# A change to a kernel

A Trainium2 kernel in raw Bass. Each change is traced through the code before it is run; then its result is given, and at the end why.

## The inputs

From the reference program:

~~~python
D_MODEL = 1024
BATCH = 1
SEQ = 512
DEPTH = 1
N_MIXERS = 4
QBLOCK = 128
NORM_EPS = 1e-6
NEG_BIG = -1e30
F32 = jnp.float32
DA_HEADS = 8
DA_HEAD_DIM = 64
DA_IN_WIDTH = 3 * DA_HEADS * 2 * DA_HEAD_DIM
NSA_HEADS = 16
NSA_KV_GROUPS = 2
NSA_HEAD_DIM = 64
NSA_QBLOCK = 64
CMP_BLOCK = 32
CMP_STRIDE = 16
CMP_HIDDEN = 256
SEL_BLOCK = 64
N_SELECT = 8
WINDOW = 512
NSA_IN_WIDTH = NSA_HEADS * NSA_HEAD_DIM + 6 * NSA_KV_GROUPS * NSA_HEAD_DIM + 3 * NSA_HEADS
GDN_HEADS = 8
GDN_HEAD_DIM = 128
GDN_CHUNK = 64
GDN_IN_WIDTH = 4 * GDN_HEADS * GDN_HEAD_DIM + 2 * GDN_HEADS
CONV_WIDTH = 4
LRU_WIDTH = D_MODEL
LRU_BLOCKS = 4
LRU_C = 8.0
N_GROUPS = 4
EXPERTS_PER_GROUP = 4
N_EXPERTS = N_GROUPS * EXPERTS_PER_GROUP
TOP_K_IN_GROUP = 2
D_EXPERT = 512
DEPTH_2 = 2
CHUNK = 64
HEAD_DIM = 64
ROPE_THETA = 10000.0
EPS = 1e-6
NEG = -1e30
A_HEADS = 8
IDX_HEADS = 4
IDX_DIM = 64
IDX_TOPK_MAX = 256
B_HEADS = 8
B_PAST_CHUNKS = 8
B_REL_CLIP = 256
C_HEADS = 8
D_HEADS = 8
D_KV_HEADS = 2
def setup_inputs(seed=0):
    out = dict(first_inputs(seed))
    for name, value in second_inputs(seed + 1).items():
        if name != "x":
            out[name + "_2"] = value
    return out
def setup_inputs(seed=0):
    import zlib
    import numpy as np
    out = dict(_drawn_inputs(seed))
    spreads = {}
    factors = {'da_q_norm': 3.175,
     'da_k_norm': 2.86,
     'da_lambda_k2': 5.115,
     'moe_b_group': 3.511,
     'moe_b_router': 16.874,
     'idx_k_ln_b_2': 45.192,
     'sinks_2': 37.552,
     'ffn_conv_b_2': 8.668,
     'norm_ffn': 3.338,
     'norm_mix_g_2': 3.858,
     'idx_k_ln_g_2': 8.0,
     'rel_bias_2': 4.61}
    for name, (base, spread) in spreads.items():
        noise = np.random.default_rng([zlib.crc32(name.encode()), seed]).standard_normal(out[name].shape)
        drawn = base * np.exp(spread * noise) if base else spread * noise
        out[name] = jnp.asarray(drawn.astype(out[name].dtype))
    for name, factor in factors.items():
        out[name] = (out[name] * factor).astype(out[name].dtype)
    return out
~~~

## The kernel

This version passes the check below. Parts that the changes do not touch are left out, as marked.

~~~python
from contextlib import ExitStack
import numpy as np
import concourse.bass as bass
from concourse import mybir
F32 = mybir.dt.float32
F32R = mybir.dt.float32r
I32 = mybir.dt.int32
U32 = mybir.dt.uint32
ALU = mybir.AluOpType
ACT = mybir.ActivationFunctionType
AX_X = mybir.AxisListType.X
P = 128
T = 512
D = 1024
DC = D // P
TT = T // P
# ... lines 17 to 97 left out
def emit_wait(eng, sem, value):
    if isinstance(value, int) and value <= 0:
        return
    eng.wait_ge(sem, value)
# ... lines 102 to 109 left out
class Stage(ExitStack):
# ... lines 111 to 113 left out
    def sem(self, name):
        s = self.nc.alloc_semaphore(f"{self.name}_{name}")
        self.sems.append(s)
        return s
    def dma_sem(self, name):
        return self.nc.alloc_semaphore(f"{self.name}_{name}")
    def __exit__(self, *exc):
        if exc[0] is None:
            nums = sorted(s.num for s in self.sems)
            first = 0
            for n in range(1, len(nums) + 1):
                if n == len(nums) or nums[n] != nums[n - 1] + 1:
                    self.nc.gpsimd.sem_clear(range(nums[first], nums[n - 1] + 1))
                    first = n
# ... lines 128 to 130 left out
class Chip:
    def __init__(self, nc, ctx, a):
        self.nc, self.ctx, self.a = nc, ctx, a
        def sb(name, shape, dt=F32):
            return ctx.enter_context(nc.sbuf_tensor(name, shape, dt))
        self.ps = ctx.enter_context(nc.psum_tensor("ps", [P, 8, 512], F32))
# ... lines 137 to 144 left out
    def product(self, out, w, x, start, stop):
        (wh, wl), (xh, xl) = w, x
        mm = self.nc.tensor.matmul
        mm(out, wh, xh, start=start, stop=False)
        mm(out, wh, xl, start=False, stop=False)
        return mm(out, wl, xh, start=False, stop=stop)
# ... lines 151 to 153 left out
    def p(self, name, i=0, n=None):
        x, y = PARAMS[name]
        return self.param[:, x + i:(y if n is None else x + i + n)]
    def bank(self, i):
        return self.ps[:, i, :]
class Place:
    def __init__(self, nc, at, prefix=""):
        self.nc, self.at, self.prefix = nc, (at + 31) // 32 * 32, prefix
    def __call__(self, name, shape, dt=F32):
        n = 4
        for x in shape[1:]:
            n *= x
        t = self.nc.alloc_sbuf_tensor_at(self.prefix + name, shape, dt, offset=self.at)
        self.at += (n + 31) // 32 * 32
        return t
class Ring:
# ... lines 170 to 172 left out
        self.high = [place(f"{name}_wh{s}", [P, DC, P], F32R) for s in range(3)]
        self.low = [place(f"{name}_wl{s}", [P, DC, P], F32R) for s in range(3)]
        self.landed, self.rounded, self.split, self.used = (
            [st.sem(f"{n}{s}") for s in range(3)] for n in ("landed", "rounded", "split", "used"))
    def load(self, sp, i):
        s, n = i % 3, i // 3
        src = self.jobs[i]
        emit_wait(sp, self.split[s], n)
        sp.dma_start(self.slab[s][:, 0:src.shape[1], :], src).then_inc(self.landed[s], 16)
    def round(self, act, i):
        if i >= len(self.jobs):
            return
        s, n = i % 3, i // 3
        k = self.jobs[i].shape[1]
        act.wait_ge(self.landed[s], 16 * n + 16)
        emit_wait(act, self.used[s], n)
        self.c.nc.scalar.copy(self.high[s][:, 0:k, :], self.slab[s][:, 0:k, :]).then_inc(self.rounded[s], 1)
    def rest(self, pool, i):
        if i >= len(self.jobs):
            return
        s, n = i % 3, i // 3
        k = self.jobs[i].shape[1]
        pool.wait_ge(self.rounded[s], n + 1)
        self.c.nc.gpsimd.tensor_tensor(self.low[s][:, 0:k, :], self.slab[s][:, 0:k, :],
                                       self.high[s][:, 0:k, :].bitcast(F32), ALU.subtract).then_inc(self.split[s], 1)
# ... lines 198 to 206 left out
    def parts(self, pe, i):
        s = i % 3
        pe.wait_ge(self.split[s], i // 3 + 1)
        return self.high[s], self.low[s]
    def done(self, mm, i):
        mm.then_inc(self.used[i % 3], 1)
    def wait_used(self, eng, i):
        eng.wait_ge(self.used[i % 3], i // 3 + 1)
class Norms:
    def __init__(self, c, st, place):
        self.c = c
        self.rs, self.ssum, self.col = place("rs", [P, T]), place("ssum", [P, T]), place("rscol", [P, TT])
# ... lines 219 to 225 left out
    def low(self, dve, k, m, gain):
# ... lines 227 to 238 left out
    def high(self, act, k, m, gain):
# ... lines 240 to 242 left out
    def square(self, act, k, m, sqt):
        self.have(act, k, m)
        if m:
            emit_wait(act, self.summed, 7 * k + max(m - 2, 0))
        else:
            emit_wait(act, self.inverted, k)
# ... lines 249 to 260 left out
    def columns(self, pe, k):
        pe.wait_ge(self.inverted, k + 1)
        for tt in range(TT):
            mm = self.c.nc.tensor.matmul(self.c.ps[:, 7, 8 * tt:8 * tt + 1], self.rs[0:1, P * tt:P * tt + P],
                                         self.c.k("ones")[0:1, 0:1], start=True, stop=True)
        mm.then_inc(self.spread, 1)
    def keep_columns(self, dve, nth):
        dve.wait_ge(self.spread, nth + 1)
        self.c.nc.vector.tensor_copy(self.col[:, :], self.c.ps[:, 7, 0:8 * TT:8]).then_inc(self.col_ok, 1)
# ... lines 270 to 273 left out
ROPE, DIRECT = ("dsa", "sink"), ("rel", "forget")
FIRST = {"rel": 4, "dsa": 0, "forget": 0, "sink": 4}
class Pairs:
    def __init__(self, c, st, name, kinds, ring, j0, o0, norms, k, buf, biases, nth, select=None):
        self.c, self.kinds, self.ring, self.j0, self.o0, self.norms, self.k = c, kinds, ring, j0, o0, norms, k
# ... lines 279 to 299 stand in the diff
    def keys(kind, qt):
        return (128 * max(qt - 1, 0) if kind == "sink" else 0), 128 * (qt + 1)
    def score_bank(self, kind, qt, s):
        k0, k1 = self.keys(kind, qt)
        ps = self.c.ps
# ... lines 305 to 323 left out
    def load_bias(self, sp, r):
# ... lines 325 to 327 left out
        emit_wait(sp, self.shifted, 8 * r)
# ... lines 329 to 336 left out
    def swap(self, sp, job):
        for r in range(4, 8):
            for i in self.parts(r)[:2]:
                if self.job(r, i) + 6 != job:
                    continue
                raw, swapped = self.buf["raw"], self.buf["swapped"]
                have, swap = ((self.q_raw, self.q_swap), (self.k_raw, self.k_swap))[i]
                sp.wait_ge(have, r - 3)
                emit_wait(sp, self.q_half2, r - 3 if i else r - 4)
                emit_wait(sp, self.k_half2, self.kv(r) - 4)
                for at in range(0, P, 32):
# ... lines 348 to 357 stand in the diff
    def gpsimd(self, pool):
        c, nc, ring, buf = self.c, self.c.nc, self.ring, self.buf
        def mask(r):
            kind, btile = self.kind(r), buf["btile"]
            if kind == "rel":
                pool.wait_ge(self.b_in, 16 * r + 16)
                for s in range(2):
                    d = btile[:, s, T - P:T]
                    nc.gpsimd.tensor_tensor(d, d, c.k("cmask"), ALU.add).then_inc(self.b_ok, 1)
            elif kind == "forget":
                pool.wait_ge(self.b_in, 64 * r + 64)
                for s in range(2):
                    for qt in range(TT):
                        d = btile[:, s, OFF[qt] + P * qt:OFF[qt] + P * qt + P]
                        nc.gpsimd.tensor_tensor(d, d, c.k("cband")[:, T - P:T], ALU.add).then_inc(self.b_ok, 1)
        def turn(r, i):
            swap, half2, ready = ((self.q_swap, self.q_half2, self.q_ok), (self.k_swap, self.k_half2, self.k_ok))[i]
            pool.wait_ge(swap, 64 * (r - 3))
            pool.wait_ge(ready, self.kv(r) if i else r)
# ... lines 377 to 390 stand in the diff
        o = (buf["o_high"], buf["o_low"])
        last = self.chunk(7)
        early = [i for i in range(DC) if i != last]
# ... lines 394 to 401 left out
        def turn(r, kind, g):
            for j in range(TT):
                if g:
                    pe.wait_ge(self.copied, 8 * (r - 1) + j + 1)
                for qt in range(j, min(TT, j + 2) if kind == "sink" else TT):
                    k0, _ = self.keys(kind, qt)
                    at = OFF[qt] + P * j - k0
# ... lines 409 to 415 stand in the diff
                    for g in range(2):
                        rows = slice(HD * g, HD * g + HD)
                        mm = nc.tensor.matmul(c.ps[rows, 7, P * j:T], v[:, j, rows], probT[:, g, j, P * j:T],
# ... lines 419 to 424 stand in the diff
                            rows = slice(HD * g, HD * g + HD)
                            mm = nc.tensor.matmul(c.ps[rows, 7, P * qt:P * qt + P], v[:, j, rows],
                                                  probT[:, g, j, P * qt:P * qt + P], start=(j == max(qt - 1, 0)),
                                                  stop=(j == qt))
            mm.then_inc(self.pv_done, 1)
# ... lines 430 to 439 stand in the diff
        for r in range(9):
# ... lines 441 to 449 stand in the diff
                if r == 1 and before_scores:
                    before_scores(pe)
                pe.wait_ge(self.q_ok, r)
                pe.wait_ge(self.k_ok, self.kv(r))
                scores(ka, ORDER if ka == "sink" else ORDER[:4])
            if go and r > 1:
                project(r, 0)
            if not go:
                pe.wait_ge(self.o_ok, 7)
# ... lines 459 to 464 left out
            if kv:
                project(r, 1)
            if not go:
                fill(1, early, True)
            if r == 0 and after_k:
                after_k(pe)
# ... lines 471 to 489 stand in the diff
        def finish(m, rest):
            pe.wait_ge(self.o_ok, 8)
            mm = ring.multiply(pe, self.o0 + m, c.bank(4 + m), o, [(j, j) for j in rest], False, True)
            ring.done(mm, self.o0 + m)
# ... lines 494 to 499 stand in the diff
        c, nc, ring, buf = self.c, self.c.nc, self.ring, self.buf
# ... lines 501 to 510 left out
        def copy_turned(r, kind, g):
            for j in range(TT):
                hi = min(T, P * (j + 2)) if kind == "sink" else T
                act.wait_ge(self.turned, 8 * (r - 1) + 4 * g + j + 1)
                nc.scalar.copy(probT[:, g, j, P * j:hi], c.ps[:, j, P * j:hi]).then_inc(self.copied, 1)
        def raw_out(r, i):
            ring.wait_used(act, self.job(r, i))
# ... lines 518 to 523 stand in the diff
            rope, kv = go and self.kind(r) in ROPE, go and not self.shared(r)
            if attend:
                exps(r, ka, ORDER if ka == "sink" else ORDER[:4])
            if rope:
# ... lines 528 to 533 stand in the diff
                ring.round(act, self.job(r, 0) + 3)
            if rope and kv:
# ... lines 536 to 538 left out
            if kv:
                ring.round(act, self.job(r, 1) + 3)
# ... lines 541 to 552 stand in the diff
    def vector(self, dve, after_q=None, after_k=None, last=None):
        c, nc, ring, buf, rs, col = self.c, self.c.nc, self.ring, self.buf, self.norms.rs, self.norms.col
        nmax, total, inv, esink, sink_u = (buf[n] for n in ("nmax", "total", "inv", "esink", "sink_u"))
        qT, kT, v, tmp, tmp2 = (buf[n] for n in ("qT", "kT", "v", "tmp", "tmp2"))
        def shift(r, kind, tiles, at):
            for t, (qt, s) in enumerate(tiles):
                i = COL[qt, s]
                dve.wait_ge(self.scored, 6 * (r - 1) + (6 if kind == "sink" else SCORED_AT[at + t]))
# ... lines 561 to 576 left out
        def direct(r, i):
            ring.wait_used(dve, self.job(r, i))
            emit_wait(dve, self.scored, 6 * r)
            dst = (qT, kT)[i]
            nc.vector.scalar_tensor_tensor(out=dst[:, :], in0=c.bank(4 + i), scalar=QK_SCALE if i == 0 else 1.0,
                                           in1=rs[:, :], op0=ALU.mult, op1=ALU.mult)\
              .then_inc((self.q_ok, self.k_ok)[i], 1)
        def rotated(r, i):
# ... lines 585 to 588 left out
            dve.wait_ge(self.rope_ok, 2)
            nc.vector.scalar_tensor_tensor(out=tmp[:, i, :], in0=c.bank(4 + i), scalar=QK_SCALE if i == 0 else 1.0,
                                           in1=buf["cosr"][:, :], op0=ALU.mult, op1=ALU.mult).then_inc(half, 1)
            dve.wait_ge(half, r - 3)
# ... lines 593 to 602 stand in the diff
                if ka == "dsa":
                    dve.wait_ge(self.select.marked, 6)
                if ka == "sink":
                    s0 = PARAMS["sinks"][0] + 2 * (r - 5)
                    pair = c.param[:, s0:s0 + 2]
                    nc.vector.tensor_copy(sink_u[:, :, 0], pair).then_inc(self.sink_ok, 1)
                    nc.vector.tensor_scalar(sink_u[:, :, 1], pair, -1.0, None, ALU.mult).then_inc(self.sink_ok, 1)
                    dve.wait_ge(self.sink_ok, 2 * (r - 4))
# ... lines 611 to 616 left out
                if go and not rope:
                    direct(r, 0)
                normalise(r, ka, ORDER[4:], 1)
            elif go and not rope:
                direct(r, 0)
# ... lines 622 to 628 stand in the diff
                self.select.top_keys(dve, r - 1, 0)
            if go and not rope:
# ... lines 631 to 633 left out
            if rope:
                rotated(r, 0)
                if kv:
# ... lines 637 to 647 stand in the diff
            if attend:
                dve.wait_ge(self.o_high, r)
                at = self.chunk(r - 1)
                nc.vector.tensor_tensor(buf["o_low"][:, at, :], c.bank(7), buf["o_high"][:, at, :].bitcast(F32),
                                        ALU.subtract).then_inc(self.o_ok, 1)
# ... lines 653 to 656 left out
class Back:
    def __init__(self, c, ring, j0, pieces, norms, k, gain, sqt, src, banks, done=None, base=0,
                 taps=None):
        self.c, self.ring, self.j0, self.pieces, self.norms, self.k = c, ring, j0, pieces, norms, k
        self.gain, self.sqt, self.src, self.banks, self.done, self.base = gain, sqt, src, banks, done, base
        self.taps = taps
    def job(self, m, a):
        return self.j0 + self.pieces * m + a
    def bank(self, m):
        return self.c.bank(self.banks[m % 3])
# ... lines 667 to 680 left out
    def vector(self, dve):
        for m in range(DC):
            self.ring.wait_used(dve, self.job(m, self.pieces - 1))
# ... lines 684 to 701 left out
class Up:
    def __init__(self, c, ring, layer, j0, norms, k, buf, sems):
        self.c, self.ring, self.layer, self.j0, self.norms, self.k, self.buf = c, ring, layer, j0, norms, k, buf
        self.evac, self.based, self.tap1, self.tap0, self.gated, self.multiplied, self.out_high, self.done = sems
        self.cw, self.cb = PARAMS["convw"][0] + layer * 2 * FC * 3, PARAMS["convb"][0] + layer * 2 * FC
    def weight(self, j, v, tap):
        at = self.cw + (j + v * FC) * 3 + tap
        return self.c.param[:, at:at + 1]
    def nth(self, j, v):
        return 2 * (FC * self.layer + j) + v
    def tensor(self, pe):
        c, ring = self.c, self.ring
# ... lines 714 to 730 left out
    def sum(self, j, v):
        return self.buf["acc"][:, 2 if v else j % 2, :]
    def scalar(self, act):
        c, nc, ring, hid = self.c, self.c.nc, self.ring, self.buf["hid_high"]
# ... lines 735 to 754 left out
    def vector(self, dve):
        c, nc, buf, ring, rs = self.c, self.c.nc, self.buf, self.ring, self.norms.rs
        dve.wait_ge(self.norms.inverted, self.k + 1)
        for j in range(FC):
# ... lines 759 to 775 left out
            dve.wait_ge(self.tap0, self.nth(j, 1) + 1)
            emit_wait(dve, self.done, jj - 1)
# ... lines 778 to 780 left out
            nc.vector.tensor_tensor(buf["hid_low"][:, j, :], c.bank(4 + j % 2), buf["hid_high"][:, j, :].bitcast(F32),
                                    ALU.subtract).then_inc(self.done, 1)
class Select:
    def __init__(self, c, st, ring, j0, norms, buf):
        self.c, self.ring, self.j0, self.norms, self.buf = c, ring, j0, norms, buf
        (self.w_in, self.w_high, self.w_ok, self.weighed) = (
            st.sem(f"sel_{n}") for n in ("w_in", "w_high", "w_ok", "weighed"))
    def begin(self, st, buf):
        self.buf.update(buf)
        (self.evac, self.meaned, self.step, self.sq, self.varred, self.rooted, self.rotated, self.ready, self.scored,
         self.reluded, self.accd, self.kready, self.logged, self.turned, self.taken, self.centred, self.wi_ok,
         self.half, self.scaled, self.marked) = (
             st.sem(f"sel_{n}") for n in (
# ... lines 794 to 798 left out
        c, ring, x, buf = self.c, self.ring, self.norms.x, self.buf
# ... lines 800 to 810 left out
    def tensor_weigh(self, pe):
        c, x, buf = self.c, self.norms.x, self.buf
        pe.wait_ge(self.w_ok, 1)
        for j in range(DC):
            mm = c.product(c.ps[0:4, 3, :], (buf["wwh"][:, j, :], buf["wwl"][:, j, :]),
                           (x[0][:, j, :], x[1][:, j, :]), j == 0, j == DC - 1)
# ... lines 817 to 823 stand in the diff
                                     c.k("ident")[0:4, 0:4])
        mm.then_inc(self.turned, 1)
        for m, i in enumerate((1, 2)):
            nc.tensor.matmul(c.bank(i), c.k("rot"), raw[:, i, :], start=True, stop=True).then_inc(self.rotated, 1)
        pe.wait_ge(self.norms.col_ok, 1)
# ... lines 829 to 839 left out
    def tensor_scores(self, pe):
        c, fin = self.c, self.buf["fin"]
        pe.wait_ge(self.ready, 3)
        pe.wait_ge(self.wi_ok, 1)
        for t, qt in enumerate((1, 2, 3)):
            for h in range(4):
# ... lines 846 to 848 left out
                c.nc.tensor.matmul(c.ps[:, h, 0:P * (qt + 1)], fin[hd, 1 + h // 2, P * qt:P * qt + P],
                                   fin[hd, 0, 0:P * (qt + 1)], start=True, stop=True).then_inc(self.scored, 1)
# ... lines 851 to 853 left out
        buf = self.buf
# ... lines 855 to 857 left out
        buf = self.buf
# ... lines 859 to 862 left out
        buf = self.buf
# ... lines 864 to 866 left out
        c, nc, buf = self.c, self.c.nc, self.buf
# ... lines 868 to 872 left out
        c, nc, buf = self.c, self.c.nc, self.buf
# ... lines 874 to 881 left out
        c, nc, buf, rs, ring = self.c, self.c.nc, self.buf, self.norms.rs, self.ring
# ... lines 883 to 885 left out
            nc.vector.tensor_tensor(buf["sraw"][:, i, :], c.bank(i), rs[:, :], ALU.mult).then_inc(self.evac, 1)
        dve.wait_ge(self.weighed, 1)
        nc.vector.tensor_tensor(buf["wiT"][0:4, :], c.ps[0:4, 3, :], rs[0:4, :], ALU.mult).then_inc(self.evac, 1)
    def vector_after_q(self, dve):
        c, nc, buf = self.c, self.c.nc, self.buf
        raw, tmp, fin, wi = (buf[n] for n in ("sraw", "stmp", "fin", "wi"))
# ... lines 892 to 903 left out
    def vector_after_k(self, dve):
        c, nc, buf = self.c, self.c.nc, self.buf
        raw, tmp, tmp2, fin = (buf[n] for n in ("sraw", "stmp", "stmp2", "fin"))
# ... lines 907 to 918 left out
    def vector_scores(self, dve):
        c, nc, buf = self.c, self.c.nc, self.buf
        wi, rel, selb = buf["wi"], buf["rel"], buf["selb"]
# ... lines 922 to 944 left out
        nc, buf = self.c.nc, self.buf
# ... lines 946 to 954 left out
        for _ in range(share):
# ... lines 956 to 962 left out
class Gate:
    def __init__(self, c, st, norms, buf):
        self.c, self.norms, self.buf = c, norms, buf
# ... lines 966 to 968 left out
    def load(self, sp):
        sp.dma_start(self.buf["wf"][:, :, :], self.c.a["w_forget"]).then_inc(self.w_in, 16)
# ... lines 971 to 975 left out
        buf = self.buf
# ... lines 977 to 979 left out
        buf = self.buf
# ... lines 981 to 984 left out
        c, buf, x = self.c, self.buf, self.norms.x
# ... lines 986 to 991 left out
    def scalar(self, act):
        c, nc, buf = self.c, self.c.nc, self.buf
        ab, e = buf["g_ab"], buf["g_e"]
# ... lines 995 to 1000 left out
    def vector(self, dve, k):
        c, nc, buf = self.c, self.c.nc, self.buf
        x, low, ab, one, cum = (buf[n] for n in ("g_x", "g_low", "g_ab", "g_one", "g_cum"))
# ... lines 1004 to 1021 left out
    def load(self, sp, g):
        sp.dma_start(self.c.h[:, 2 * g:2 * g + 2, :], self.c.a["xT"][:, 2 * g:2 * g + 2, :]).then_inc(self.landed[g], 16)
# ... lines 1024 to 1030 left out
        self.c, self.ring, self.norms, self.buf = c, ring, norms, buf
        self.o0 = 24
# ... lines 1033 to 1042 left out
    def job(self, r, i):
        return 3 * r + i
    def score_bank(self, qt, s):
        n, ps = P * (qt + 1), self.c.ps
# ... lines 1047 to 1071 left out
        c, nc, ring, buf, x = self.c, self.c.nc, self.ring, self.buf, self.norms.x
# ... lines 1073 to 1095 left out
        def project(r, i, ready=None):
            mm = ring.multiply(pe, self.job(r, i), c.bank(4 + i), x, [(j, j) for j in range(DC)], True, True, ready)
            ring.done(mm, self.job(r, i))
# ... lines 1099 to 1108 left out
        def turn_v(r):
            pe.wait_ge(self.v_copied, r + 1)
            for j in range(TT):
                mm = nc.tensor.transpose(c.ps[:, 6, P * j:P * j + P], vT[:, P * j:P * j + P], c.k("ident"))
            mm.then_inc(self.v_turned, 1)
# ... lines 1114 to 1173 left out
        c, nc, ring, buf = self.c, self.c.nc, self.ring, self.buf
# ... lines 1175 to 1230 left out
        c, nc, buf = self.c, self.c.nc, self.buf
# ... lines 1232 to 1240 left out
        nc, buf = self.c.nc, self.buf
# ... lines 1242 to 1248 left out
        c, nc, ring, buf, rs, col = self.c, self.c.nc, self.ring, self.buf, self.norms.rs, self.norms.col
# ... lines 1250 to 1338 left out
        self.c, self.ring, self.norms, self.buf, self.experts = c, ring, norms, buf, experts
        self.j0 = 24
# ... lines 1341 to 1344 left out
    def bank(self, m):
        return self.c.bank(4 + m % 3)
    def store(self, sp):
        sp.wait_ge(self.rowed, 8)
        for tt in range(TT):
# ... lines 1350 to 1354 left out
        c, nc, ring, buf = self.c, self.c.nc, self.ring, self.buf
        xw, wr = buf["xw"], buf["wr"]
        def chunk(i, rows=True):
            pe.wait_ge(self.whole_ok, i + 1)
            nc.tensor.matmul(c.ps[0:20, 2, :], wr[:, i, :], xw[:, i, :], start=(i == 0), stop=(i == DC - 1))\
              .then_inc(self.logits, 1)
            if rows:
                turn(i)
# ... lines 1363 to 1378 left out
        chunk(7, rows=False)
        pe.wait_ge(self.norms.summed, 14)
        for tt in range(TT):
# ... lines 1382 to 1385 left out
        for tt in range(TT):
# ... lines 1387 to 1391 left out
        c, nc, ring, buf, norms = self.c, self.c.nc, self.ring, self.buf, self.norms
# ... lines 1393 to 1426 left out
        self.c, self.out, self.buf, self.listed = c, out, buf, listed
# ... lines 1428 to 1431 left out
    def load(self, sp):
        c, a, buf = self.c, self.c.a, self.buf
        sp.dma_start(buf["wr"][:, :, :], a["w_route"]).then_inc(self.out.w_in, 16)
        sp.dma_start(buf["rec"][:, :, :, :], a["rec"]).then_inc(self.rec_in, 16)
        sp.dma_start(c.slots[:, 24, :], a["empty"][0:P, :]).then_inc(self.rec_in, 16)
# ... lines 1437 to 1441 left out
        c, buf = self.c, self.buf
# ... lines 1443 to 1459 left out
        nc, buf = self.c.nc, self.buf
# ... lines 1461 to 1464 left out
        c, nc, buf = self.c, self.c.nc, self.buf
# ... lines 1466 to 1469 left out
        first = c.k("first")
# ... lines 1471 to 1522 left out
        for tt in range(TT):
# ... lines 1524 to 1547 left out
        c, nc, buf = self.c, self.c.nc, self.buf
# ... lines 1549 to 1551 left out
        for tt in range(TT):
            nc.vector.tensor_scalar(C[:, tt, :], c.k("iota"), dst[:, tt:tt + 1], None, ALU.is_equal)\
                .then_inc(self.found2, 1)
        for tt in range(TT):
# ... lines 1556 to 1559 left out
        c, nc, buf = self.c, self.c.nc, self.buf
# ... lines 1561 to 1575 left out
        self.c, self.buf, self.route, self.ring, self.ring_job = c, buf, route, ring, ring_job
# ... lines 1577 to 1591 left out
    def last(self, eng):
        return eng.value_load(self.c.tiles[0:1, 24:25], min_val=PAIRS // P - 1, max_val=MAX_TILES - 1)
    def nth(self, i, k, end=False):
# ... lines 1595 to 1597 left out
    def buffer(self, i, k, end=False):
        return (k if isinstance(i, int) and i == 0 else (k - 8 if end else k) + 2) % RING
    def parted(self, i, k, end=False):
# ... lines 1601 to 1605 left out
    def rest(self, dve, i, k, end=False):
        b = self.buffer(i, k, end)
        dve.wait_ge(self.rounded, self.nth(i, k, end) + 1)
        self.c.nc.vector.tensor_tensor(self.buf["wl"][b][:, :], self.piece(k), self.buf["wh"][b][:, :].bitcast(F32),
                                       ALU.subtract).then_inc(self.split, 1)
    def round(self, act, i, k, end=False):
        if k % 2 == 0:
            act.wait_ge(self.w_in[k // 2], 16 * i + (0 if k >= 8 else 16))
        emit_wait(act, self.used, self.nth(i, k, end) - RING + 1)
        self.c.nc.scalar.copy(self.buf["wh"][self.buffer(i, k, end)][:, :], self.piece(k)).then_inc(self.rounded, 1)
# ... lines 1616 to 1622 left out
    def load(self, sp, i, first, before, expert=None):
        a, slabs = self.c.a, self.slabs
        e = expert
        if e is None:
            e = sp.value_load(self.c.tiles[0:1, bass.ds(i, 1)], min_val=0, max_val=N_EXP - 1)
        x = first // 4
        src = a[("w_gate", "w_up", "w_down")[x]]
        for k in (first, first + 2):
            if before is not None:
                for j in (k, k + 1):
                    wait_apart(sp, *self.parted(before, j), self.passed_sp)
            n = slabs["gud"[x]].shape[1] // 2
            at = slice(n * (k - first) // 2, n * (k - first) // 2 + n)
            rows = src[e:e + 1, :, at] if isinstance(e, int) else src[bass.ds(e, 1), :, at]
            sp.dma_start(slabs["gud"[x]][:, at, :], rows.rearrange("a p k m -> (a p) k m")).then_inc(self.w_in[k // 2], 16)
# ... lines 1638 to 1647 left out
        repeat(sp, self.count(sp), body, peel=2)
# ... lines 1649 to 1654 left out
        for tt in range(TT):
# ... lines 1656 to 1662 left out
        c, nc, buf = self.c, self.c.nc, self.buf
# ... lines 1664 to 1707 left out
        c, nc, buf = self.c, self.c.nc, self.buf
        xT, hT, hh, xg, high, low = (buf[n] for n in ("xT", "hT", "hh", "xg", "wh", "wl"))
# ... lines 1710 to 1731 left out
        def down(i, at, end=False):
# ... lines 1733 to 1769 left out
        down(n, n, end=True)
        pe.wait_ge(self.hot, 2 * TT)
        for some in (range(5), range(5, DC)):
# ... lines 1773 to 1785 left out
                    mm = nc.tensor.matmul(c.ps[:, DEALT[m], P * tt:P * tt + P], buf["sum"][0][:, tt, P * m:P * m + P],
                                          c.k("ident"), start=False, stop=(tt == TT - 1))
# ... lines 1788 to 1792 left out
        c, nc, buf = self.c, self.c.nc, self.buf
# ... lines 1794 to 1851 left out
        c, nc, buf = self.c, self.c.nc, self.buf
# ... lines 1853 to 1900 left out
            nc.vector.tensor_tensor(buf["sum"][0][:, tt, :], buf["sum"][0][:, tt, :], buf["sum"][1][:, tt, :], ALU.add)\
# ... lines 1902 to 1911 left out
def first_half(c, ring, at, mem, after, select):
    nc, a = c.nc, c.a
    with Stage(nc, "one") as st:
        norms = FirstNorms(c, st, Place(nc, mem["norms"], "one_"))
        base = mem["free"]
        buf = {}
        p = Place(nc, base, "one_")
        for n, shape, dt in (("o_high", [P, DC, T], F32R), ("o_low", [P, DC, T], F32R), ("qT", [P, T], F32),
                             ("kT", [P, T], F32), ("vT", [P, T], F32), ("v", [P, TT, P], F32),
                             ("raw", [P, 2, T], F32), ("tmp", [P, 2, T], F32), ("prob", [P, 2, PW], F32),
                             ("probT", [P, TT, T], F32), ("btile", [P, 2, T], F32), ("oraw", [P, T], F32),
                             ("osq", [P, T], F32)):
# ... lines 1924 to 1927 left out
        high, low = [], []
# ... lines 1929 to 1981 left out
        with nc.Block("one") as block:
            @block.sync
            def _(sp):
# ... lines 1985 to 2012 left out
            def _(pool):
# ... lines 2014 to 2021 left out
            def _(pe):
# ... lines 2023 to 2029 left out
            def _(act):
# ... lines 2031 to 2057 left out
            def _(dve):
# ... lines 2059 to 2084 left out
def second_half(c, ring, at, mem, norms, select):
    nc, a = c.nc, c.a
    with Stage(nc, "two") as st:
        sem = st.sem
        wf, base = mem["wf"], mem["free"]
        ab = {}
        p = Place(nc, base)
        for n, shape, dt in (("o_high", [P, DC, T], F32R), ("o_low", [P, DC, T], F32R), ("qT", [P, T], F32),
# ... lines 2093 to 2096 left out
                             ("nmax", [P, 8], F32), ("total", [P, 8], F32), ("inv", [P, 8], F32),
                             ("esink", [P, 8], F32), ("sink_u", [P, 2, 2], F32), ("sqt", [P, 2, T], F32)):
# ... lines 2099 to 2107 stand in the diff
        for n in ("g_x", "g_ab", "g_e", "g_one", "g_cum", "g_low"):
            ab[n] = p(n, [8, T])
        ab.update(wf)
        fb = {}
        p = Place(nc, base)
# ... lines 2113 to 2118 left out
        scaled, out_sem = sem("scaled"), sem("out")
        up_sems = [sem(n) for n in ("evac", "based", "tap1", "tap0", "gated", "multiplied", "out_high", "done")]
        done, taps = up_sems[-1], up_sems[3]
# ... lines 2122 to 2126 left out
        att = [Pairs(c, st, "even", ("rel", "dsa"), ring, at["a0"], at["o0"], norms, 0, ab, rel_bias, 0,
                     select=select),
# ... lines 2129 to 2135 left out
        with nc.Block("two") as block:
            @block.sync
            def _(sp):
# ... lines 2139 to 2154 left out
            def _(pool):
# ... lines 2156 to 2165 left out
            def _(pe):
# ... lines 2167 to 2181 left out
            def _(act):
# ... lines 2183 to 2197 left out
            def _(dve):
# ... lines 2199 to 2215 left out
def build(nc, a):
    with ExitStack() as ctx:
# ... lines 2218 to 2223 left out
        keep.at = mem["x"] + 2 * 4 * DC * T
        def chunks(w, n):
# ... lines 2226 to 2231 stand in the diff
            return [w[j, :, v] for j in range(FC) for v in range(2)]
# ... lines 2233 to 2241 stand in the diff
            jobs += more
        with Stage(nc, "weights") as st:
            ring = Ring(c, st, keep, "ring", jobs)
            mem["free"] = keep.at
            norms = Norms(c, st, Place(nc, mem["norms"], "two_"))
            select = Select(c, st, ring, at["idx"], norms, mem["ww"])
# ... lines 2248 to 2250 left out
def pack(inputs):
# ... lines 2252 to 2254 left out
    def fm(w):
        k, m = w.shape
        return np.ascontiguousarray(w.reshape(k // P, P, m // P, P).transpose(2, 1, 0, 3))
    def mv(w):
        k, m = w.shape
# ... lines 2260 to 2265 stand in the diff
    def put(name, value):
        x, y = PARAMS[name]
# ... lines 2268 to 2286 left out
    we, wo = i["even_w_in_2"][0], i["odd_w_in_2"][0]
    ki = we[:, 1792:1856]
    ug = i["ffn_w_up_2"]
    out = {
        "xT": np.ascontiguousarray(i["x"][0].T.reshape(DC, P, T).transpose(1, 0, 2)),
        "params": par, "consts": consts, "alibi": alibi, "rec": rec, "empty": empty,
        "relE": np.ascontiguousarray(i["rel_bias_2"][0][:, np.clip(511 - np.arange(640), -256, 256) + 256]),
        "w_da": qkv(wd[:, 0:1024], wd[:, 1024:2048], wd[:, 2048:3072]),
        "w_da_out": fm(i["da_w_out"][0]),
        "w_route": mv(np.concatenate([i["moe_w_group"][0], i["moe_w_router"][0]], axis=1)),
# ... lines 2297 to 2308 stand in the diff
    }
    for layer in range(2):
        f = fm(ug[layer])
        out[f"w_ff_up{layer}"] = np.ascontiguousarray(np.stack([f[:FC], f[FC:]], axis=2))
# ... lines 2313 to 2331 left out
~~~

## The check

Each version is built for the chip and then run in the instruction-level simulator with its race detector on. The run must end, and the outputs must be finite and agree with the reference within bounds. A version can fail by a data race, a semaphore race, a deadlock, NaN or inf, wrong values, a read of memory that it has not written, or a refusal by the build. The simulator fills memory that was never written with NaN and refuses most reads of bytes that still belong to an earlier tile.

## Change 1, to the kernel above

~~~diff
--- before.py
+++ after.py
@@ -279,21 +279,27 @@
         self.buf, self.biases, self.nth, self.select = buf, biases, nth, select
         names = ("b_in", "b_ok", "q_raw", "k_raw", "q_swap", "k_swap", "q_half", "k_half", "q_half2", "k_half2",
                  "q_ok", "k_ok", "v_ok", "scored", "shifted", "expd", "inv_ok", "inv2_ok", "normed", "turned",
-                 "copied", "pv_done", "o_high", "o_ok", "sink_ok", "v_copied", "v_turned", "rope_ok")
+                 "copied", "pv_done", "o_high", "o_ok", "sink_ok", "v_copied", "v_turned", "rope_ok", "v_all", "v_out")
         (self.b_in, self.b_ok, self.q_raw, self.k_raw, self.q_swap, self.k_swap, self.q_half, self.k_half,
          self.q_half2, self.k_half2, self.q_ok, self.k_ok, self.v_ok, self.scored, self.shifted, self.expd,
          self.inv_ok, self.inv2_ok, self.normed, self.turned, self.copied, self.pv_done, self.o_high, self.o_ok,
-         self.sink_ok, self.v_copied, self.v_turned, self.rope_ok) = (st.sem(f"{name}_{n}") for n in names)
+         self.sink_ok, self.v_copied, self.v_turned, self.rope_ok, self.v_all, self.v_out) = (st.sem(f"{name}_{n}") for n in names)
+        self.v_of = buf["v_of"]
     def kind(self, r):
         return self.kinds[r // 4]
     def shared(self, r):
         return r < 8 and self.kind(r) == "sink" and r % 4 > 0
     def parts(self, r):
-        return (0,) if self.shared(r) else (0, 1, 2)
+        if r < 8 and self.kind(r) == "sink":
+            return (0,) if self.shared(r) else (0, 1, 2)
+        return (0, 1) if r < 8 else (0, 1, 2)
+    def vjobs(self, g):
+        return self.j0 + (0 if self.select and g == 0 else 6 if self.select else 2)
     def kv(self, r):
         return sum(not self.shared(n) for n in range(r))
     def job(self, r, i):
-        return self.j0 + sum(len(self.parts(n)) for n in range(r)) + i
+        early = 4 if self.select else 0
+        return self.j0 + early + (4 if r else 0) + sum(len(self.parts(n)) for n in range(r)) + i
     def chunk(self, r):
         return FIRST[self.kind(r)] + r % 4
     @staticmethod
@@ -348,10 +354,12 @@
                     to = at + 32 if at % 64 == 0 else at - 32
                     sp.dma_start(swapped[to:to + 32, :], raw[at:at + 32, i, :]).then_inc(swap, 16)
     def sync(self, sp, before_bias=None):
+        at = self.j0 + 3
         for r in range(1, 9):
-            for i in self.parts(r):
-                self.swap(sp, self.job(r, i))
-                self.ring.load(sp, self.job(r, i))
+            while at <= self.job(r, self.parts(r)[-1]):
+                self.swap(sp, at)
+                self.ring.load(sp, at)
+                at += 1
             if r == 1 and before_bias:
                 before_bias(sp)
             self.load_bias(sp, r - 1)
@@ -377,14 +385,20 @@
             pool.wait_ge(self.rope_ok, 2)
             nc.gpsimd.tensor_tensor(buf["tmp2"][:, i, :], buf["swapped"][:, :], buf["sinr"][:, :], ALU.mult)\
               .then_inc(half2, 1)
+        def rest_v(g):
+            for n in range(4):
+                ring.rest(pool, self.vjobs(g) + n + 3)
+        if self.select:
+            rest_v(0)
         for r in range(8):
             rope = self.kind(r) in ROPE
             for i in self.parts(r):
-                if i == 2:
-                    mask(r)
                 ring.rest(pool, self.job(r, i) + 3)
                 if rope and i < 2:
                     turn(r, i)
+            if r == 0:
+                rest_v(1)
+            mask(r)
     def tensor(self, pe, after_q=None, after_k=None, after_v=None, turned_v=None, before_scores=None):
         c, nc, ring, buf, x = self.c, self.c.nc, self.ring, self.buf, self.norms.x
         qT, kT, vT, v, raw, prob, probT = (buf[n] for n in ("qT", "kT", "vT", "v", "raw", "prob", "probT"))
@@ -409,7 +423,11 @@
                     mm = nc.tensor.transpose(c.ps[:, j, P * qt:P * qt + P], prob[:, g, at:at + P], c.k("ident"))
                 mm.then_inc(self.turned, 1)
         def values(r, kind):
-            pe.wait_ge(self.v_ok, self.kv(r))
+            if kind == "sink":
+                pe.wait_ge(self.v_ok, 1)
+            else:
+                pe.wait_ge(self.v_all, 8 if kind == "dsa" else 4)
+                v = self.v_of[self.chunk(r - 1)]
             if kind != "sink":
                 for j in range(TT):
                     pe.wait_ge(self.copied, 8 * (r - 1) + 4 + j + 1)
@@ -419,6 +437,7 @@
                                               start=(j == 0), stop=(j == TT - 1))
             else:
                 pe.wait_ge(self.copied, 8 * r)
+                v = buf["v"]
                 for qt in range(TT):
                     for j in range(max(qt - 1, 0), qt + 1):
                         for g in range(2):
@@ -430,10 +449,24 @@
         def project(r, i, ready=None):
             mm = ring.multiply(pe, self.job(r, i), c.bank(4 + i), x, [(j, j) for j in range(DC)], True, True, ready)
             ring.done(mm, self.job(r, i))
+        def project_v(g):
+            for n in range(4):
+                high, low = ring.parts(pe, self.vjobs(g) + n)
+                w = [t.rearrange("p (a b) m -> p a (b m)", a=2) for t in (high, low)]
+                for tt in range(TT):
+                    if n == 0 and g and tt > 1:
+                        pe.wait_ge((self.q_ok, self.k_ok)[tt - 2], 1)
+                    for a in range(2):
+                        mm = c.product(c.bank(self.v_banks(g)[tt]),
+                                       [h[:, 2 * n + a, P * tt:P * tt + P] for h in x], [t[:, a, :] for t in w],
+                                       n == 0 and a == 0, n == 3 and a == 1)
+                    if n == 3 and tt < TT - 1:
+                        mm.then_inc(self.v_out, 1)
+                ring.done(mm, self.vjobs(g) + n)
         def fill(m, some, start):
             ring.multiply(pe, self.o0 + m, c.bank(4 + m), o, [(j, j) for j in some], start, False)
-        def turn_v(r):
-            pe.wait_ge(self.v_copied, r + 1)
+        def turn_v():
+            pe.wait_ge(self.v_copied, 1)
             for j in range(TT):
                 mm = nc.tensor.transpose(c.ps[:, 6, P * j:P * j + P], vT[:, P * j:P * j + P], c.k("ident"))
             mm.then_inc(self.v_turned, 1)
@@ -441,9 +474,15 @@
             attend, go = r > 0, r < 8
             ka = self.kind(r - 1) if attend else None
             kv = go and not self.shared(r)
+            if r == 0 and self.select:
+                self.norms.columns(pe, self.k)
+                pe.wait_ge(self.norms.col_ok, self.nth + 1)
+                project_v(0)
+            if r == 0:
+                emit_wait(pe, self.v_all, 4 if self.select else 0)
             if go and r <= 1:
                 emit_wait(pe, self.q_ok, r)
-                project(r, 0, None if r else self.x_ready)
+                project(r, 0, None if r or self.select else self.x_ready)
                 if r == 0 and after_q:
                     after_q(pe)
             if attend:
@@ -471,19 +510,20 @@
             if attend:
                 pe.wait_ge(self.normed, 8 * r)
                 turn(r, ka, 0)
-            if kv:
-                emit_wait(pe, self.v_ok, r)
+            if r == 0:
+                project_v(1)
+                if after_v:
+                    after_v(pe)
+            if go and 2 in self.parts(r):
                 project(r, 2)
-                if r == 0 and after_v:
-                    after_v(pe)
-            if not go:
-                pe.wait_ge(self.v_ok, self.kv(8))
             if attend:
                 turn(r, ka, 1)
                 values(r, ka)
-            if kv:
-                turn_v(r)
-                if r == 0 and turned_v:
+            if go and 2 in self.parts(r):
+                turn_v()
+            if r == 0:
+                pe.wait_ge(self.v_all, 8 if self.select else 4)
+                if turned_v:
                     turned_v(pe)
         half = len(early) // 2 + 1
         fill(2, early[:half], True)
@@ -494,6 +534,8 @@
         finish(0, [last])
         finish(1, [last])
         finish(2, early[half:] + [last])
+    def v_banks(self, g):
+        return (6, 3, 4, 5) if g else (4, 5, 6, 7)
     def x_ready(self, pe, j):
         pe.wait_ge(self.norms.xlow, 8 * self.k + j + 1)
     def scalar(self, act, first=None, middle=None, last=None):
@@ -518,6 +560,9 @@
             emit_wait(act, (self.q_ok, self.k_ok)[i], r)
             nc.scalar.activation(raw[:, i, :], c.bank(4 + i), ACT.Copy, scale=QK_SCALE if i == 0 else 1.0)\
               .then_inc((self.q_raw, self.k_raw)[i], 1)
+        def round_v(g):
+            for n in range(4):
+                ring.round(act, self.vjobs(g) + n + 3)
         for r in range(9):
             attend, go = r > 0, r < 8
             ka = self.kind(r - 1) if attend else None
@@ -528,6 +573,8 @@
                 raw_out(r, 0)
             if attend and ka != "sink":
                 exps(r, ka, ORDER[4:])
+            if r == 0 and self.select:
+                round_v(0)
             if r == 0 and first:
                 first(act)
             if go:
@@ -541,12 +588,14 @@
             if attend:
                 copy_turned(r, ka, 0)
                 copy_turned(r, ka, 1)
-            if kv:
+            if r == 0:
+                round_v(1)
+                if last:
+                    last(act)
+            if go and 2 in self.parts(r):
                 ring.wait_used(act, self.job(r, 2))
                 nc.scalar.copy(vT[:, :], c.bank(6)).then_inc(self.v_copied, 1)
                 ring.round(act, self.job(r, 2) + 3)
-                if r == 0 and last:
-                    last(act)
             if attend:
                 act.wait_ge(self.pv_done, r)
                 nc.scalar.copy(buf["o_high"][:, self.chunk(r - 1), :], c.bank(7)).then_inc(self.o_high, 1)
@@ -593,10 +642,25 @@
             dve.wait_ge(half2, r - 3)
             emit_wait(dve, self.scored, 6 * r)
             nc.vector.tensor_tensor(dst[:, :], tmp[:, i, :], tmp2[:, i, :], ALU.add).then_inc(ok, 1)
+        def values_out(g):
+            dve.wait_ge(self.norms.col_ok, self.nth + 1)
+            kind = self.kinds[1] if self.select and g else self.kinds[0]
+            first = FIRST[kind]
+            for tt in range(TT):
+                if tt < TT - 1:
+                    dve.wait_ge(self.v_out, 3 * (g if self.select else 0) + tt + 1)
+                else:
+                    ring.wait_used(dve, self.vjobs(g) + 3)
+                nc.vector.tensor_scalar(buf["v_all"][:, first:first + 4, P * tt:P * tt + P],
+                                        c.bank(self.v_banks(g)[tt]).rearrange("p (j e) -> p j e", j=4),
+                                        col[:, tt:tt + 1], None, ALU.mult).then_inc(self.v_all, 1)
         for r in range(9):
             attend, go = r > 0, r < 8
             ka = self.kind(r - 1) if attend else None
             rope, kv = go and self.kind(r) in ROPE, go and not self.shared(r)
+            if r == 0 and self.select:
+                self.norms.keep_columns(dve, self.nth)
+                values_out(0)
             if attend:
                 if ka in DIRECT:
                     dve.wait_ge(self.b_ok, (2 if ka == "rel" else 8) * r)
@@ -622,7 +686,8 @@
             if r == 0:
                 for n, t in (("cos", "cosr"), ("sin", "sinr")):
                     nc.vector.tensor_tensor(buf[t][:, :], c.k(n), rs[:, :], ALU.mult).then_inc(self.rope_ok, 1)
-                self.norms.keep_columns(dve, self.nth)
+                if not self.select:
+                    self.norms.keep_columns(dve, self.nth)
                 if after_q:
                     after_q(dve)
             if self.select and 0 < r < 5:
@@ -637,11 +702,10 @@
                     rotated(r, 1)
             if self.select and 0 < r < 5:
                 self.select.top_keys(dve, r - 1, 1)
-            if kv:
-                dve.wait_ge(self.v_turned, r + 1)
-                emit_wait(dve, self.pv_done, r)
-                if r == 0:
-                    dve.wait_ge(self.norms.col_ok, self.nth + 1)
+            if r == 0:
+                values_out(1)
+            if go and 2 in self.parts(r):
+                dve.wait_ge(self.v_turned, 1)
                 nc.vector.tensor_tensor(v[:, :, :], c.bank(6).rearrange("p (a e) -> p a e", a=TT),
                                         col[:, :].unsqueeze(2).broadcast_to([P, TT, P]), ALU.mult)\
                   .then_inc(self.v_ok, 1)
@@ -817,7 +881,6 @@
         mm.then_inc(self.weighed, 1)
     def tensor_after_q(self, pe):
         c, nc, raw = self.c, self.c.nc, self.buf["sraw"]
-        self.norms.columns(pe, 0)
         pe.wait_ge(self.evac, 4)
         for tt in range(TT):
             mm = nc.tensor.transpose(c.ps[:, 3, 8 * tt:8 * tt + 4], self.buf["wiT"][0:4, P * tt:P * tt + P],
@@ -2099,9 +2162,13 @@
             ab[n] = p(n, shape, dt)
         top = p.at
         p = Place(nc, base)
-        for n, shape, dt in (("sraw", [P, 3, T], F32), ("stmp", [P, 3, T], F32), ("stmp2", [P, T], F32),
-                             ("fin", [P, 3, T], F32), ("wiT", [4, T], F32), ("wi", [P, TT, 4], F32)):
+        for n, shape, dt in (("sraw", [P, 3, T], F32), ("stmp", [P, 3, T], F32), ("stmp2", [P, T], F32)):
             ab[n] = p(n, shape, dt)
+        p = Place(nc, base + 40960)
+        for n, shape, dt in (("fin", [P, 3, T], F32), ("wiT", [4, T], F32), ("wi", [P, TT, 4], F32)):
+            ab[n] = p(n, shape, dt)
+        ab["v_all"] = Place(nc, base + 16384)("v_all", [P, DC, T])
+        ab["v_of"] = [Place(nc, base + 16384 + 4 * T * m)(f"v_of{m}", [P, TT, P]) for m in range(DC)]
         p = Place(nc, base + 32768 + 8192 + 12288 + 10240)
         ab["rel"] = p("rel", [P, 2, 4, T])
         p = Place(nc, base)
@@ -2226,6 +2293,8 @@
             return [w[m] for m in range(n)]
         def heads(w, n=4):
             return [w[r, i] for r in range(n) for i in range(3)]
+        def some(w, first, end):
+            return [w[r, i] for r in range(first, end) for i in range(2)]
         def thirds(w):
             return [w[m, :, lo:hi] for m in range(DC) for lo, hi in ((0, 8), (8, 15), (15, 22))]
         def pairs(w):
@@ -2233,9 +2302,11 @@
         jobs, at = [], {}
         for name, more in (("da", heads(a["w_da"], 8)), ("o", chunks(a["w_da_out"], DC)),
                            ("idx", [a["w_idx"][i] for i in (2, 0, 1)]),
-                           ("a0", heads(a["w_rel"]) + heads(a["w_dsa"])), ("o0", chunks(a["w_even_out"], DC)),
+                           ("a0", chunks(a["w_rel_v"], 4) + some(a["w_rel"], 0, 1) + chunks(a["w_dsa_v"], 4)
+                            + some(a["w_rel"], 1, 4) + some(a["w_dsa"], 0, 4)), ("o0", chunks(a["w_even_out"], DC)),
                            ("u0", pairs(a["w_ff_up0"])), ("d0", thirds(a["w_ff_down0"])),
-                           ("a1", heads(a["w_fgt"]) + [a["w_snk"][i] for i in (0, 4, 5, 1, 2, 3)]),
+                           ("a1", some(a["w_fgt"], 0, 1) + chunks(a["w_fgt_v"], 4) + some(a["w_fgt"], 1, 4)
+                            + [a["w_snk"][i] for i in (0, 4, 5, 1, 2, 3)]),
                            ("o1", chunks(a["w_odd_out"], DC)), ("u1", pairs(a["w_ff_up1"])),
                            ("d1", thirds(a["w_ff_down1"]))):
             at[name] = len(jobs)
@@ -2260,6 +2331,10 @@
         return np.ascontiguousarray(w.reshape(k // P, P, m).transpose(1, 0, 2))
     def qkv(q, k, v):
         return np.ascontiguousarray(np.stack([fm(q), fm(k), fm(v)], axis=1))
+    def qk(q, k):
+        return np.ascontiguousarray(np.stack([fm(q), fm(k)], axis=1))
+    def byk(w):
+        return np.ascontiguousarray(mv(w).reshape(P, 4, 2 * w.shape[1]).transpose(1, 0, 2).reshape(4, P, DC, P))
     def by_group(w):
         return w.reshape(-1, 2, 4, HD).transpose(0, 2, 1, 3).reshape(-1, 8 * HD)
     par = np.zeros((P, N_PARAM), np.float32)
@@ -2297,12 +2372,12 @@
         "w_gate": np.ascontiguousarray(i["moe_w_gate"][0].reshape(N_EXP, DC, P, D_EXP).transpose(0, 2, 1, 3)),
         "w_up": np.ascontiguousarray(i["moe_w_up"][0].reshape(N_EXP, DC, P, D_EXP).transpose(0, 2, 1, 3)),
         "w_down": np.ascontiguousarray(i["moe_w_down"][0].reshape(N_EXP, 4, P, D).transpose(0, 2, 1, 3)),
-        "w_dsa": qkv(we[:, 0:512], we[:, 512:1024], we[:, 1024:1536]),
+        "w_dsa": qk(we[:, 0:512], we[:, 512:1024]), "w_dsa_v": byk(we[:, 1024:1536]),
         "w_idx": fm(np.concatenate([we[:, 1536:1792], ki, ki], axis=1)),
         "w_idxw": mv(we[:, 1856:1860]),
-        "w_rel": qkv(we[:, 1860:2372], we[:, 2372:2884], we[:, 2884:3396]),
+        "w_rel": qk(we[:, 1860:2372], we[:, 2372:2884]), "w_rel_v": byk(we[:, 2884:3396]),
         "w_even_out": fm(i["even_w_out_2"][0]),
-        "w_fgt": qkv(wo[:, 0:512], wo[:, 512:1024], wo[:, 1024:1536]),
+        "w_fgt": qk(wo[:, 0:512], wo[:, 512:1024]), "w_fgt_v": byk(wo[:, 1024:1536]),
         "w_forget": mv(wo[:, 1536:1544]),
         "w_snk": fm(np.concatenate([by_group(wo[:, 1544:2056]), wo[:, 2056:2312]], axis=1)),
         "w_odd_out": fm(np.concatenate([i["odd_w_out_2"][0][:512], by_group(i["odd_w_out_2"][0][512:].T).T])),
~~~

### Trace

1. Diff in order.
- `Pairs.__init__`: semaphores `v_all`, `v_out`; `self.v_of`.
- `parts`, `vjobs`, `job`: ring numbering.
- `sync`: loads by a running `at` from `j0 + 3`.
- `gpsimd`: `rest_v`, `mask` moved to the end of r.
- `tensor`: `project_v`, banks 4,5,6,7 (g=0) and 6,3,4,5 (g=1); `values` reads `v_of`; `turn_v` only for sink.
- `scalar`: `round_v`, `last` moved.
- `vector`: `values_out`, `keep_columns` earlier in the even layer.
- `Select`: `columns` removed from `tensor_after_q`.
- `second_half`: `fin`, `wiT`, `wi` at base+40960; `v_all`, `v_of` at base+16384.
- `build`, `pack`: job order, `byk`, `qk`.

2. Names: 28 plus 2 strings against 30 targets. `v` in `values` is now local: non-sink assigns `v_of[...]` first, and sink assigns `buf["v"]` before its loop. `ab["v_of"]` exists before `att`. No unbound name shows.

3. Job numbers, even layer: values 0..3, rel pair 0 at 4,5, dsa values 6..9, rel pairs 1..3 at 10..15, dsa 16..23. `job(0,0)` = 4, `vjobs(1)` = 6, `job(1,0)` = 8+2 = 10, `job(7,1)` = 23. Odd: 0,1; values 2..5; 6..11; sink 12,13,14 then 15,16,17. `job(4,0)` = 4+8 = 12 and `job(5,0)` = 15. The lists agree. The last loads reach `job(8,2)` = 26 and 20, the same prefetch of three as before.

4. Weight layout: `byk` turns [P,8,512] into four [P,8,128] blocks, each with two contiguous k-chunks of 512. `p (a b) m -> p a (b m)` gives [P,2,512]; `2*n + a` names the same chunk of x. The product is x (128 columns stationary) against 512 moving columns, one 2 KiB bank, within the limit the Trainium skill's PSUM page gives. Start is at n=0,a=0 and stop at n=3,a=1. The four interleaved groups sit in four banks, so one start clears no other group's bits.

5. Value bytes: `v_all` chunk m occupies base+16384+2048m, and `v_of[m]` starts there. tt at column 128tt matches [P,TT,P]. Chunk for rel 4..7, dsa 0..3, forget 0..3 matches `first`. These bytes are `o_low`. Could `o_low` overwrite values still needed? It writes chunk(r-1) after `o_high`, which follows `pv_done`, and that chunk's values were read by that very pass. No later pass needs them.

6. Counts: `v_out` is 3 per g; even g=1 waits 4,5,6. Tile 3 waits for `used` of the last value job. `v_all` is 4 then 8; rel and forget wait 4, dsa 8. One engine increments each, so the counts are unambiguous. Sink's `v_ok` 1 fits its single value job.

7. Even start: PE issues `columns`, waits `col_ok` 1, then `project_v(0)`. `columns` writes bank 7; `keep_columns` now runs before `values_out(0)`, so bank 7 is read before value tile 3 lands there. PE waits `v_all` 4 before `project(0,0)` reuses bank 4. Dropping `x_ready` is covered because indexer products and `tensor_weigh` read every x chunk on PE; their hook order is not printed.

8. Second group: banks 4 and 5 wait `q_ok` 1 and `k_ok` 1, after `direct` read them. Bank 6 held a value tile of the first group in the even layer, read before PE passed `v_all` 4. Bank 3: is the transposed `wiT` read still open? `tensor_after_q` writes it, and `vector_after_q` makes `wi`; `tensor_after_k` runs before `project_v(1)`, with its waits left out. `tensor_scores` has its own `wi_ok` wait, now later than this write. The printed lines neither order nor disprove it.

9. After the group PE waits `v_all` 8 (odd 4) before `turned_v`, so scores in banks 0..3 and pass r=1 meet read banks. `after_v` runs before that wait; its banks are not printed. In passes r≥1, `project(r,2)` exists only at r=4, with bank 6 long read.

10. Prefetch against bias, even: SP at r=1 loads 3..11, then bias 0, then 12,13. Pool rests through 12 before `mask(0)`. Load 12 needs split 9 and `load_bias(0)` has no `shifted` wait, so it comes. r=1: Activation rounds 13, then 14; load 14 stands behind bias 1, which waits `shifted` 8. Both `exps` calls precede round 14, so those shifts are done. Pool's rest 14 waits likewise, then `mask(1)`. No cycle.

11. Odd start: SP loads 3..7, then `before_bias`, bias 0, then 8. Activation's `round_v(1)` rounds 5..8 before `last(act)`. Were the gate's scalar work in `last` and awaited by `before_bias`, that would be a circle. The hook assignment is left out; `first` and `middle` are also available. This stays open without evidence of a fault.

12. Swaps: dsa `job(4,0)` = 16 swaps at load 22, now in SP's r=7, after bias calls 4 and 5. Would those wait `shifted` 40 first? For sink, the swap already stood at load 18 in r=8 after bias 6, so rope kinds cannot take that wait in passing code; `mask` also treats only rel and forget. Load 21 needs split 18, while pool has rested 19 before waiting for the swap. No circle.

13. Moved scratch: `sraw`, `stmp`, `stmp2` end at base+14336, below `v_all`. `fin` to 47104, `wiT` to 49152, `wi` to 49216 lie where the printed offset sum puts `raw`, `tmp`, `tmp2`. Those are first written at r=4, after the indexer scores. The odd gate's six rows end at 12288, clear of 16384.

14. Operands: `tensor_scalar` reads fp32 PSUM [P,4,128] with a [P,1] SBUF scalar and writes fp32 SBUF, legal for Vector. Removing the r=8 `v_ok` wait is harmless, since in the odd layer r=5's `values` already waited 1, and in the even layer PE waited `v_all` 8 at r=0.

15. Weighing: numbering, layout, counts and the addresses of the overlays close on printed lines. The riskiest new access is `project_v(1)` into bank 3; no printed line closes it directly, and `tensor_after_k` before it is the likely order. The odd round of job 8 is the second risk. With no certain fault found, the forecast is a pass, with a PSUM race or a hang as the alternatives.

Verdict before the run: it passes the check (chance of passing: 66 in 100).

### Result

The version failed with a data race.

~~~text
PsumBankConflict: PSUM bank conflict (core 0): PE WRITE(ps) and the earlier DVE READ(ps) both use PSUM bank 3, partitions 0-31, and nothing orders them: the earlier instruction is DVE instruction #720 and engine PE is only synchronized with DVE instructions through #719.
Prior Instruction I-13355 : DVE TensorCopy wait:S[two_sel_turned]>=1 out=[dt.float32@wi_4595_set:[[16, 128], [1, 16]]] in=[dt.float32@ps_set+1536:[[4096, 128], [8, 4], [1, 4]]]  update:S[two_sel_wi_ok]++1
Current Instruction I-5831 :  PE Matmult out=[dt.float32@ps_set+1536:[[4096, 128], [1, 512]]] in=[dt.float32r@ring_wh2_60_set:[[1024, 128], [1, 512]], dt.float32r@two_x_high_67_set+128:[[4096, 128], [1, 128]]] start_tensor_calc=True stop_tensor_calc=False tile_size=(128, 128) tile_position=(0, 0) 
  Fi
~~~

## Why change 1 failed

Another version passed the same check. Against the failing version:

~~~diff
--- before.py
+++ after.py
@@ -456,6 +456,8 @@
                 for tt in range(TT):
                     if n == 0 and g and tt > 1:
                         pe.wait_ge((self.q_ok, self.k_ok)[tt - 2], 1)
+                    if n == 0 and g and tt == 1 and self.select:
+                        pe.wait_ge(self.select.wi_ok, 1)
                     for a in range(2):
                         mm = c.product(c.bank(self.v_banks(g)[tt]),
                                        [h[:, 2 * n + a, P * tt:P * tt + P] for h in x], [t[:, a, :] for t in w],
@@ -2168,7 +2170,7 @@
         for n, shape, dt in (("fin", [P, 3, T], F32), ("wiT", [4, T], F32), ("wi", [P, TT, 4], F32)):
             ab[n] = p(n, shape, dt)
         ab["v_all"] = Place(nc, base + 16384)("v_all", [P, DC, T])
-        ab["v_of"] = [Place(nc, base + 16384 + 4 * T * m)(f"v_of{m}", [P, TT, P]) for m in range(DC)]
+        ab["v_of"] = [ab["v_all"][:, m, :].rearrange("p (a e) -> p a e", a=TT) for m in range(DC)]
         p = Place(nc, base + 32768 + 8192 + 12288 + 10240)
         ab["rel"] = p("rel", [P, 2, 4, T])
         p = Place(nc, base)
~~~

The message reports the even layer's second value group. `v_banks(1)` is `(6, 3, 4, 5)`, so `tt == 1` writes bank 3. I-5831 matches: it reads `two_x_high` at +128, writes 512 columns at `ps`+1536 with start set, and uses ring slot 2 (24+8+3+6 = 41, and 41 % 3 = 2). I-13355 is the Vector copy of the transposed indexer weights from bank 3 into `wi`, which raises `wi_ok`.

Nothing printed makes PE wait for that copy. The new waits on `q_ok` and `k_ok` apply only for `tt > 1`, and the message puts PE's knowledge of DVE at #719, one short of #720. Before the change the value projection used bank 6. The next printed writer of bank 3, `tensor_scores`, comes after `pe.wait_ge(self.wi_ok, 1)`.

The repair puts `pe.wait_ge(self.select.wi_ok, 1)` before that write. The copy's own wait is on `turned`, which PE raises earlier in `tensor_after_q`, so this is real ordering, and the passing run shows that it closes no cycle. The deciding rule, an ordering per bank and quadrant, is in the message and in the Trainium skill's page "PSUM — Partial Sum Buffer". An overlap on a chip would raise `PSUM_COLLISION` and spoil the read; PE running ahead would overwrite the weights. Much PE work lies between, so a hit may be rare.

The repair also makes `v_of` a view of `v_all`. The message does not concern that line.

The trace in hindsight. Step 8 reached the exact place, asking about bank 3 and the transposed `wiT` read, and even noted that `tensor_scores` has its own `wi_ok` wait "now later than this write". It left the question open, and step 15 turned it into "`tensor_after_k` before it is the likely order". The printed loop does call `after_k(pe)` before `project_v(1)`, so that order is right, but PE issuing `tensor_after_k` first does not by itself order a Vector read, and no printed line shows a wait in it that does. The evidence was the loop itself: `if n == 0 and g and tt > 1` gives no wait at `tt == 1`, and the only printed wait on `wi_ok` stands in `tensor_scores`.

Step 5 compared addresses only. `v_all` was written and `v_of{m}` read as separately placed tensors; whether the simulator would refuse that read as another tensor's bytes is not run. The passing version removes the question with a view, so a second failure there is possible, not shown.

The recounted job numbers, `v_out` counts and scratch offsets hold. Step 11's possible circle and step 10's prefetch order are untouched by the repair, and the passing run showed no hang.

To carry over. When a projection moves to other PSUM banks, list for each bank the last read or write by each other engine and find what orders it (such as a wait on its semaphore) before the first new write; a wait standing only before a later writer does not cover it.
